# Two-layer transformer forward pass with latent attention, retention, sparse attention and experts

A Trainium2 kernel in Tile, and a series of changes to it. Each change is traced through the code, then its result is given.

The kernel runs 256 tokens of width 1024 through two layers, keeping tokens on the 128 partitions in two chunks and holding the residual stream in `x`. Weights stream by DMA into rotating SBUF tiles, are for most projections split into high and low parts by `unit`, and feed TensorE matmuls whose PSUM tiles come from the tags `s`, `o` and `b`. ScalarE does exponentials, tanh and squares, VectorE does most elementwise work, and GpSimd takes some of the small `rstd` chains. The second layer ends in routed experts that gather up to 64 tokens per expert and accumulate residual and expert outputs in four PSUM tiles `yacc`, with a `tc.If` branch for experts that received more. Tile derives the semaphores from the reads and writes of each tile and gives a tile its slot at its first write.

## The inputs

The reference program's inputs, by name, type and shape:

~~~text
x: float32 [1, 256, 1024]
positions: int32 [1, 256]
ln_mix_pre: float32 [1, 1024]
w_in: float32 [1, 1024, 5824]
lambda_q1: float32 [1, 64]
lambda_k1: float32 [1, 64]
lambda_q2: float32 [1, 64]
lambda_k2: float32 [1, 64]
da_subln: float32 [1, 128]
q_a_norm: float32 [1, 384]
w_uq: float32 [1, 384, 1536]
kv_a_norm: float32 [1, 256]
w_ukv: float32 [1, 256, 2048]
w_proj_a: float32 [1, 1024, 1024]
w_proj_b: float32 [1, 1024, 1024]
w_o: float32 [1, 1024, 1024]
ln_mix_post: float32 [1, 1024]
ln_ffn_pre: float32 [1, 1024]
w_ffn_gate: float32 [1, 1024, 2816]
w_ffn_up: float32 [1, 1024, 2816]
w_ffn_down: float32 [1, 2816, 1024]
ln_ffn_post: float32 [1, 1024]
c_2: float32 [1, 1024]
w_ada_2: float32 [1, 1024, 6144]
b_ada_2: float32 [1, 6144]
norm_mix_g_2: float32 [1, 1024]
w_in_2: float32 [1, 1024, 4296]
ret_gn_g_2: float32 [1, 1024]
dsa_kv_norm_g_2: float32 [1, 128]
w_dsa_kv_up_2: float32 [1, 128, 128]
rel_bias_2: float32 [32, 8]
w_ret_out_2: float32 [1, 1024, 1024]
w_dsa_out_2: float32 [1, 512, 1024]
w_gate_2: float32 [1, 1024, 2048]
b_gate_2: float32 [1, 2048]
w_o_2: float32 [1, 1024, 1024]
norm_ffn_g_2: float32 [1, 1024]
w_group_router_2: float32 [1, 1024, 4]
b_group_router_2: float32 [1, 4]
w_expert_router_2: float32 [1, 1024, 16]
b_expert_router_2: float32 [1, 16]
w_exp_gate_2: float32 [1, 16, 1024, 256]
w_exp_up_2: float32 [1, 16, 1024, 256]
w_exp_down_2: float32 [1, 16, 256, 1024]
norm_final_g_2: float32 [1024]
~~~

## The kernel

This version passes the check below. Parts that the changes do not touch are left out, as marked.

~~~python
import math
import numpy as np
import concourse.bass as bass
import concourse.tile as tile
from concourse import mybir
F32 = mybir.dt.float32
F32R = mybir.dt.float32r
BF16 = mybir.dt.bfloat16
I32 = mybir.dt.int32
AF = mybir.ActivationFunctionType
ALU = mybir.AluOpType
AX = mybir.AxisListType
T = 256
D = 1024
FF = 2816
EPS = 1e-6
ADA_FFN = 4
RSQRT_MAGIC = 1597463007.0 - 2.0 ** 22 - 2.0 ** 31
GN_EPS = 1e-5
NEG = -1e30
ROPE_INV = np.array(
    [1065353216, 1061157137, 1058010522, 1054337179, 1050798235, 1047712803, 1043732615, 1040747895,
# ... lines 23 to 26 left out
CP = {}
def _const_pack():
    cols = []
    def put(name, a):
        a = np.asarray(a, np.float32)
        CP[name] = (sum(c.shape[1] for c in cols), a.shape[1])
        cols.append(a)
    p = np.arange(128)
    put("before", p[:, None] < p[None, :])
    put("iota64", np.tile(np.arange(1, 65), (128, 1)))
    put("inv", np.tile(ROPE_INV, (128, 1)))
# ... lines 38 to 42 left out
    put("desc4", np.tile(4.0 - np.arange(4), (128, 1)))
    put("desc16", np.tile(16.0 - np.arange(16), (128, 1)))
    return np.ascontiguousarray(np.concatenate(cols, 1))
def _decay():
    lg = np.log(1.0 - 2.0 ** (-5.0 - np.arange(8)))
    j = np.arange(128)[:, None]
    i = np.arange(256)[None, :]
    ok = (j // 64) <= (i // 64)
    m = np.exp(lg[:, None, None] * np.abs(i - j)[None]) * ok[None] * 0.125
    return np.ascontiguousarray(m.transpose(1, 0, 2).reshape(128, 2048).astype(np.float32))
def _buckets():
    rel = 256 - np.arange(512)
    n = np.abs(rel)
    nf = np.maximum(n, 1).astype(np.float32)
    large = 8 + (np.log(nf / np.float32(8)) / np.float32(math.log(16.0)) * np.float32(8)).astype(np.int32)
    b = (rel > 0) * 16 + np.where(n < 8, n, np.minimum(large, 15))
    return np.ascontiguousarray((np.arange(32)[:, None] == b[None, :]).astype(np.float32))
CONSTS = {"ident": np.eye(128, dtype=np.float32), "cpack": _const_pack(), "decay": _decay(), "buckets": _buckets()}
COLS = [("c_2", 8), ("ln_mix_pre", 8), ("ln_ffn_pre", 8), ("norm_mix_g_2", 8), ("norm_ffn_g_2", 8),
        ("b_gate_2", 16), ("ret_gn_g_2", 8), ("q_a_norm", 3), ("kv_a_norm", 2), ("da_subln", 1),
        ("dsa_kv_norm_g_2", 1), ("b_ada_2", 48)]
LAMBDAS = ("lambda_q1", "lambda_k1", "lambda_q2", "lambda_k2")
# ... lines 65 to 74 left out
def build(tc, A, out, dbg=None):
    nc = tc.nc
    V, S, G, PE = nc.vector, nc.scalar, nc.gpsimd, nc.tensor
    PSUM = bass.MemoryType.PSUM
    from contextlib import ExitStack
    es = ExitStack()
    def pool(name, bufs, **kw):
        return es.enter_context(tc.tile_pool(name=name, bufs=bufs, **kw))
    def sub(ap, off, dims):
        return bass.AP(tensor=ap.tensor, offset=ap.offset + off, ap=dims)
    with es:
# ... lines 86 to 96 left out
        def B(shape, dt=F32):
            return big.tile(shape, dt, tag="big", name="big")
        class Lazy:
            def __init__(self, shape, dt):
                self.d, self.shape, self.dt = {}, shape, dt
            def __getitem__(self, i):
                if i not in self.d:
                    self.d[i] = B(self.shape, self.dt)
                return self.d[i]
        class Chunks:
            def __init__(self, dt=F32):
                self.t = Lazy([128, 4, 256], dt)
            def __getitem__(self, k):
                return self.t[k // 4][:, k % 4, :]
            def pair(self, j):
                return self.t[j // 2][:, 2 * (j % 2):2 * (j % 2) + 2, :]
        class Rows:
            def __init__(self, dt=F32):
                self.t = Lazy([128, 2, 512], dt)
            def __call__(self, c, n0, n):
                return self.t[n0 // 512][:, c, n0 % 512:n0 % 512 + n]
        def P(which, shape):
            return {"s": ps_s, "o": ps_o, "b": ps_b}[which].tile(shape, F32, tag=which, name=which)
        th = ["d"]
        def small(n, dt=F32):
            tag = f"sm{n}{th[0]}"
            return sm.tile([128, n], dt, tag=tag, name=tag, bufs=16 if th[0] == "a" else 6)
        def T2(shape, dt=F32):
            tag = "t2" + th[0]
            return wk.tile(shape, dt, tag=tag, name=tag, bufs=5 if th[0] == "d" else 3)
        def as_thread(name, f, *a):
            old, th[0] = th[0], name
            f(*a)
            th[0] = old
        def show(name, ap):
            if dbg is not None:
                dbg(name, ap)
        posi = cst.tile([128, 2], I32, name="posi")
        x = cst.tile([128, 2, D], F32, name="x")
        cpk = cst.tile([128, CONSTS["cpack"].shape[1]], F32, name="cpk")
        ident = cst.tile([128, 128], F32, name="ident")
        nc.sync.dma_start(x[:, 0, :], A["x"][0, 0:128, :])
        nc.sync.dma_start(ident, A["ident"])
        def K(name):
            o, n = CP[name]
            return cpk[:, o:o + n]
        COL = {}
# ... lines 144 to 147 left out
        colp = cst.tile([128, r0], F32, name="colp")
        def load_cols():
            prow = T2([128, 128])
            nc.sync.dma_start(prow[:r0, :], A["p_cols"])
            pt = P("b", [128, r0])
            PE.transpose(pt, prow[:r0, :], ident[:r0, :r0])
            V.tensor_copy(colp, pt)
        def col(name, j=0, n=1):
            return colp[:, COL[name] + j:COL[name] + j + n]
        def square_sum(src, n, acc, dim):
            m = 512 if th[0] == "d" else 128
            junk = wk.tile([128, m], BF16, tag="junk" + th[0], name="junk", bufs=1)
            S.activation(junk[:, :n], src, AF.Square, scale=math.sqrt(0.5 / dim), accum_out=acc)
        def rstd(eng, n, eps, a, b=None, scale=1.0):
            h = small(n)
            if b is not None:
                eng.tensor_scalar(h, a, b, 0.5 * eps, op0=ALU.add, op1=ALU.add)
            else:
                eng.tensor_scalar(h, a, scale, 0.5 * eps, op0=ALU.mult, op1=ALU.add)
            y = small(n)
            eng.tensor_scalar(y.bitcast(I32), h.bitcast(I32), -0.5, RSQRT_MAGIC, op0=ALU.mult, op1=ALU.add)
            for _ in range(3):
                t = small(n)
                y2 = small(n)
                if n == 1:
                    eng.tensor_scalar(t, y, y, h, op0=ALU.mult, op1=ALU.mult)
                    eng.tensor_scalar(y2, t, 1.5, y, op0=ALU.subtract, op1=ALU.mult)
                else:
                    t2 = small(n)
                    eng.tensor_tensor(t, y, y, op=ALU.mult)
                    eng.tensor_tensor(t2, t, h, op=ALU.mult)
                    if eng is V:
                        V.scalar_tensor_tensor(y2, t2, 1.5, y, op0=ALU.subtract, op1=ALU.mult)
                    else:
                        t3 = small(n)
                        eng.tensor_scalar(t3, t2, 1.5, None, op0=ALU.subtract)
                        eng.tensor_tensor(y2, t3, y, op=ALU.mult)
                y = y2
            return y
        def split(hi, lo, src):
            S.activation(hi, src, AF.Copy)
            V.tensor_tensor(lo, src, hi.bitcast(F32), op=ALU.subtract)
        def stream(shape, srcs):
            raw = rawp.tile(shape, F32, tag="raw", name="raw")
            for dst, src in srcs(raw):
                nc.sync.dma_start(dst, src)
            return raw
        def unit(raw):
            kc, n = raw.shape[1], raw.shape[2]
            hi = hip.tile([128, kc, n], F32R, tag="hi", name="hi")
            lo = lop.tile([128, kc, n], F32R, tag="lo", name="lo")
            S.activation(hi, raw, AF.Copy)
            m = max(kc // 2, 1)
            for a in range(0, kc, m):
                V.tensor_tensor(lo[:, a:a + m], raw[:, a:a + m], hi[:, a:a + m].bitcast(F32), op=ALU.subtract)
            return hi, lo
        def wslice(w, k0, kc, n0, n):
            return w[k0 * 128:(k0 + kc) * 128, n0:n0 + n].rearrange("(c p) n -> p c n", p=128)
        def mm3(o, a, b, start, stop):
            PE.matmul(o, a[0], b[0], start=start, stop=False)
            PE.matmul(o, a[0], b[1], start=False, stop=False)
            PE.matmul(o, a[1], b[0], start=False, stop=stop)
        def tok_block(act, w, n0, n, kc=8, src=None):
            acc = [P("b", [128, n]) for _ in range(2)]
            for k0 in range(0, kc, 4):
                m = min(4, kc - k0)
                raw = stream([128, m, n], src(k0) if src else lambda r: [(r, wslice(w, k0, m, n0, n))])
                for k1 in range(0, m, 2):
                    ks = range(k1, min(k1 + 2, m))
# ... lines 217 to 222 left out
        def feat_block(act, w, n0, kc=8, src=None):
            raw = stream([128, kc, 256], src or (lambda r: [(r, wslice(w, 0, kc, n0, 256))]))
            acc = P("b", [128, 2, 256])
            for f in range(2):
                u = unit(raw[:, :, f * 128:(f + 1) * 128])
                for k in range(kc):
                    mm3(acc[:, f, :], [b[:, k, :] for b in u], [a[k] for a in act], k == 0, k == kc - 1)
            return acc
        def transposes(dst, srcs):
            for i, s in enumerate(srcs):
                PE.transpose(dst[:, i, :], s, ident)
        def load_row(src, off=0):
            r = B([128, D])
            nc.sync.dma_start(r, sub(src, off, [[0, 128], [1, D]]))
            return r
        def row_rstd(c):
            ss = small(2)
            for h in range(2):
                square_sum(x[:, c, h * 512:(h + 1) * 512], 512, ss[:, h:h + 1], D)
            return rstd(G if c else V, 1, EPS, ss[:, 0:1], ss[:, 1:2])
# ... lines 243 to 276 left out
        def rope(z, cos, sin, n, dst):
            m1 = T2([128, n, 2, 32], F32)
            m2 = T2([128, n, 2, 32], F32)
            part, pitch = z.ap[0], z.ap[-1]
            zz = z.rearrange("p (h s d) -> p h s d", s=2, d=32)
            swp = bass.AP(tensor=z.tensor, offset=z.offset + 32, ap=[z.ap[0], [64, n], [-32, 2], [1, 32]])
            V.tensor_tensor(m1, zz, cos[:, None, None, :].to_broadcast([128, n, 2, 32]), op=ALU.mult)
            V.tensor_tensor(m2, swp, sin.rearrange("p (s d) -> p s d", s=2)[:, None, :, :].to_broadcast([128, n, 2, 32]),
                            op=ALU.mult)
            V.tensor_tensor(dst.rearrange("p (h s d) -> p h s d", s=2, d=32), m1, m2, op=ALU.add)
        def rev(a):
            n = a.ap[-1][1]
            return bass.AP(tensor=a.tensor, offset=a.offset + (n - 1), ap=[a.ap[0], [-1, n]])
        PARTS = ((0, 0, 128), (1, 128, 384))
        mask_q = cst.tile([128, 128], BF16, name="mask_q")
        mask_k = cst.tile([128, 64], BF16, name="mask_k")
# ... lines 293 to 296 left out
        def scores(sc, terms, o):
            for c, a, b in PARTS:
                for i, (q, k) in enumerate(terms):
                    PE.matmul(sc[:, a:b], q[:, c * 128:(c + 1) * 128], k[:, 0:b - a], start=(i == 0), stop=False)
                PE.matmul(sc[:, b - 64:b], mask_q[o:o + 64, :], mask_k[o:o + 64, :], start=False, stop=True)
        def exps(p, sc, mx_nb, s, scale):
            S.activation(p, sc, AF.Exp, bias=mx_nb, scale=scale, accum_out=s)
        def softmax(sc, scale):
            mx, nb, s, r = small(2), small(2), small(2), small(2)
            p = wk.tile([128, 768], F32, tag="p", name="p", bufs=3)
# ... lines 307 to 315 left out
        def probs_T(blocks):
            pt = P("s", [128, 3, 128])
            transposes(pt, blocks)
            t = wk.tile([128, 384], F32, tag="pT", name="pT", bufs=3)
            S.activation(t, pt.rearrange("p a b -> p (a b)"), AF.Copy)
            return t
# ... lines 322 to 334 left out
        nlam = cst.tile([128, 1], F32, name="nlam")
        V.tensor_tensor(nlam, le[:, 1:2], le[:, 0:1], op=ALU.subtract)
        V.tensor_scalar(nlam, nlam, -(0.8 - 0.6), None, op0=ALU.add)
        csil = cst.tile([128, 8], F32, name="csil")
        ct = cst.tile([128, 8], F32, name="ct")
# ... lines 340 to 342 left out
        one1 = cst.tile([128, 128], F32, name="one1")
        V.memset(one1, 1.0)
        modT = cst.tile([128, 6, 8], F32, name="modT")
        def modc(i):
            return modT[:, i, :]
# ... lines 348 to 368 left out
        def mod_cols(v):
            m = mod_m[v]
            pt = P("b", [128, 8])
            for k in range(8):
                PE.matmul(pt[:, k:k + 1], m[:, k * 128:(k + 1) * 128], one1[:, 0:1], start=True, stop=True)
            V.tensor_tensor(modT[:, v, :], pt, col("b_ada_2", v * 8, 8), op=ALU.add)
        ada_gen = ada_steps()
        def ada(n):
            for _ in range(n):
                next(ada_gen, None)
        nc.sync.dma_start(posi, A["p_positions"])
        nc.sync.dma_start(cpk, A["cpack"])
        posf = cst.tile([128, 2], F32, name="posf")
        V.tensor_copy(posf, posi)
        cosb = cst.tile([128, 2, 32], F32, name="cosb")
        sinb = cst.tile([128, 2, 64], F32, name="sinb")
        ang = wk.tile([128, 2, 32], F32, tag="ang", name="ang", bufs=1)
# ... lines 386 to 390 left out
        for off, dst in ((0.25, cosb), (0.0, sinb[:, :, 32:64])):
            kk = wk.tile([128, 2, 32], F32, tag="rk", name="rk", bufs=3)
            V.tensor_scalar(kk, ang, 1.0 / (2 * np.pi), off, op0=ALU.mult, op1=ALU.add)
            k1 = wk.tile([128, 2, 32], F32, tag="rk", name="rk", bufs=3)
            V.tensor_scalar(k1, kk, 12582912.0, None, op0=ALU.add)
            k2 = wk.tile([128, 2, 32], F32, tag="rk2", name="rk2", bufs=1)
            V.tensor_scalar(k2, k1, -12582912.0, None, op0=ALU.add)
            r = ang
            for cc in (C1, C2, C3):
                rn = wk.tile([128, 2, 32], F32, tag="rk", name="rk", bufs=3)
                V.scalar_tensor_tensor(rn, k2, -cc, r, op0=ALU.mult, op1=ALU.add)
                r = rn
            if off:
                r2 = wk.tile([128, 2, 32], F32, tag="rk", name="rk", bufs=3)
                V.tensor_scalar(r2, r, off * 2 * np.pi, None, op0=ALU.add)
                r = r2
            r3 = wk.tile([128, 2, 32], F32, tag="rk", name="rk", bufs=3)
# ... lines 408 to 424 left out
        def qkv(j):
            rope_T(hT, w_in, j * 512, qT.t[j], cos1, sin1)
            rope_T(hT, w_in, 1024 + j * 512, kT.t[j], cos1, sin1)
            acc = tok_block(hT, w_in, 2048 + j * 512, 512)
            for c in range(2):
                S.activation(va(c, j * 512, 512), acc[c], AF.Copy)
        def latent(src, n, c):
            ss = small(1)
            square_sum(src, n, ss, n)
            r = rstd(G if c else V, 1, EPS, ss)
            zn = T2([128, 384], F32)
            V.tensor_scalar(zn[:, :n], src, r, None, op0=ALU.mult)
            return zn
        def latent_T(zn, n, gain, hi, lo, c):
            m = n // 128
            pt = P("b", [128, 4, 128])
            transposes(pt, [zn[:, i * 128:(i + 1) * 128] for i in range(m)])
            f = T2([128, 4, 128], F32)
            for i in range(m):
                V.tensor_scalar(f[:, i, :], pt[:, i, :], gain[:, i:i + 1], None, op0=ALU.mult)
            split(hi[:, 0:m, c * 128:(c + 1) * 128], lo[:, 0:m, c * 128:(c + 1) * 128], f[:, :m, :])
        def heads_T(o2, dst, hp, gain, mul):
            pt = P("s", [128, 4, 128])
            transposes(pt, [o2[:, h, c, :] for h in range(2) for c in range(2)])
            V.tensor_scalar(dst.pair(hp), pt.rearrange("p (h c) t -> p h (c t)", h=2), gain, mul,
                            op0=ALU.mult, op1=ALU.mult)
        def split_chunks(src):
            hi, lo = Chunks(F32R), Chunks(F32R)
            for j in range(4):
                split(hi.pair(j), lo.pair(j), src.pair(j))
            return hi, lo
        da_scale = 64 ** -0.5
        def da_pair(hp):
            po = P("o", [128, 2, 2, 128])
            for hh in range(2):
                h = 2 * hp + hh
                p = wk.tile([128, 2, 384], F32, tag="p", name="p", bufs=3)
                mx, nb, s, r, nr = small(4), small(4), small(4), small(4), small(2)
                for i in range(2):
                    o = i * 64
# ... lines 465 to 477 left out
                                           op0=ALU.mult, op1=ALU.add)
                pT = probs_T([p[:, 0, i * 128:(i + 1) * 128] for i in range(3)])
                vh = [va(c, h * 128, 128) for c in range(2)]
                PE.matmul(po[:, hh, 0, :], pT[:, 0:128], vh[0], start=True, stop=True)
                PE.matmul(po[:, hh, 1, :], pT[:, 128:256], vh[0], start=True, stop=False)
                PE.matmul(po[:, hh, 1, :], pT[:, 256:384], vh[1], start=False, stop=True)
            ss = small(4)
            for i in range(4):
                square_sum(po[:, i // 2, i % 2, :], 128, ss[:, i:i + 1], 128)
            r = rstd(V, 4, EPS, ss)
            o2 = T2([128, 2, 2, 128], F32)
            for i in range(4):
                V.tensor_scalar(o2[:, i // 2, i % 2, :], po[:, i // 2, i % 2, :], r[:, i:i + 1], None, op0=ALU.mult)
            heads_T(o2, oa, hp, col("da_subln"), 0.8)
        def gate(dst, act, w, n0, j, bias=None):
            acc = feat_block(act, w, n0 + j * 256)
            t = dst.pair(j)
            if bias is None:
                S.activation(t, acc, AF.Tanh, scale=0.5)
            else:
                for f in range(2):
                    S.activation(t[:, f, :], acc[:, f, :], AF.Tanh, bias=bias[:, 2 * j + f:2 * j + f + 1], scale=0.5)
        ma, mb = Chunks(), Chunks()
        gates1 = iter([(ma, 3776, j) for j in range(4)] + [(mb, 4800, j) for j in range(4)])
        def gate1():
            dst, n0, j = next(gates1)
            gate(dst, hT, w_in, n0, j)
# ... lines 505 to 510 left out
        latc = [B([128, 3, 256], F32R) for _ in range(2)]
        latk = B([128, 2, 2, 256], F32R)
        acc = tok_block(hT, w_in, 3072, 384)
        zq = [latent(acc[c], 384, c) for c in range(2)]
        acc = tok_block(hT, w_in, 3456, 320)
        for c in range(2):
            latent_T(zq[c], 384, col("q_a_norm", 0, 3), latc[0], latc[1], c)
        krT = cst.tile([128, 256], F32, tag="krT", name="krT")
        krs = T2([128, 2, 2, 64])
        zk = [latent(acc[c][:, 0:256], 256, c) for c in range(2)]
        for c in range(2):
            rope(acc[c][:, 256:320], cos1(c), sin1(c), 1, krs[:, c, 0, :])
            V.tensor_copy(krs[:, c, 1, :], krs[:, c, 0, :])
        gate1()
        for c in range(2):
            latent_T(zk[c], 256, col("kv_a_norm", 0, 2), latk[:, 0], latk[:, 1], c)
        pt = P("b", [128, 2, 128])
        transposes(pt, [krs[:, c].rearrange("p a b -> p (a b)") for c in range(2)])
        V.tensor_copy(krT, pt.rearrange("p c t -> p (c t)"))
        latk = (latk[:, 0], latk[:, 1])
        qn = Chunks()
        qr = B([128, 4, 256])
        w_uq = A["w_uq"][0]
        latq = [[a[:, k, :] for k in range(3)] for a in latc]
        def queries_rope():
            acc = tok_block(latq, None, 0, 512, 3, lambda k0: lambda r: [
                (r[:, k, :].rearrange("p (h d) -> p h d", d=64),
                 w_uq[k * 128:(k + 1) * 128, :].rearrange("p (h d) -> p h d", d=192)[:, :, 128:192]) for k in range(3)])
            rope_T(None, None, 0, qr, cos1, sin1, acc)
        def queries(hp):
            acc = feat_block(latq, None, 0, 3, lambda r: [
                (r[:, :, f * 128:(f + 1) * 128], wslice(w_uq, 0, 3, (2 * hp + f) * 192, 128)) for f in range(2)])
            S.activation(qn.pair(hp), acc, AF.Copy)
# ... lines 544 to 546 left out
        def keys_values(g):
            u = unit(stream([128, 2, 512], lambda r: [(r, wslice(w_ukv, 0, 2, g * 512, 512))]))
            acc = P("b", [128, 2, 256])
            for f in range(2):
                for k in range(2):
                    mm3(acc[:, f, :], [b[:, k, f * 256:f * 256 + 128] for b in u], [a[:, k, :] for a in latk],
                        k == 0, k == 1)
            S.activation(kn.pair(g), acc, AF.Copy)
            acc = P("b", [128, 2, 256])
            for c in range(2):
                for k in range(2):
                    mm3(acc[:, c, :].rearrange("p (h d) -> p h d", d=128),
                        [a[:, k, c * 128:(c + 1) * 128] for a in latk],
                        [b[:, k, :].rearrange("p (h d) -> p h d", d=256)[:, :, 128:256] for b in u],
                        k == 0, k == 1)
            V.tensor_copy(vb.t[g // 2][:, :, g % 2 * 256:g % 2 * 256 + 256], acc)
        ob = Chunks()
        mla_scale = 192 ** -0.5
        def mla_pair(hp):
            po = P("o", [128, 2, 256])
            for hh in range(2):
# ... lines 568 to 572 left out
                vh = [vb(c, h * 128, 128) for c in range(2)]
                PE.matmul(po[:, hh, 0:128], vh[0], pT[:, 0:128], start=True, stop=True)
                PE.matmul(po[:, hh, 128:256], vh[0], pT[:, 128:256], start=True, stop=False)
                PE.matmul(po[:, hh, 128:256], vh[1], pT[:, 256:384], start=False, stop=True)
            S.activation(ob.pair(hp), po, AF.Copy)
        for hp in range(4):
            if hp == 0:
                queries_rope()
                gate1()
            queries(hp)
            keys_values(hp)
            as_thread("a", mla_pair, hp)
            gate1()
            if hp in (1, 2):
                gate1()
        oaT = split_chunks(oa)
        for j in range(4):
            ada(1)
            acc = feat_block(oaT, A["w_proj_a"][0], j * 256)
            V.scalar_tensor_tensor(ma.pair(j), ma.pair(j), 1.0, acc, op0=ALU.add, op1=ALU.mult)
        def out_acc():
            return [[P("s", [128, 512]), P("s", [128, 512])], [P("s", [128, 512]), P("o", [128, 512])]]
        def out_step(acc, act, w, j, k0, nk):
# ... lines 596 to 598 left out
            for i, h in ((0, 0), (0, 1), (1, 0), (1, 1)):
                c, h = (i, h) if last else (h, i)
                for k in range(2):
                    mm3(acc[c][h], [a[:, k, c * 128:(c + 1) * 128] for a in act], [b[:, k, :] for b in us[h]],
                        2 * j + k == k0, 2 * j + k == nk - 1)
        def half_split(m):
            hi = T2([128, 2, 256], F32R)
            lo = T2([128, 2, 256], F32R)
            S.activation(hi, m, AF.Copy, scale=0.5)
            V.scalar_tensor_tensor(lo, m, 0.5, hi.bitcast(F32), op0=ALU.mult, op1=ALU.subtract)
            return hi, lo
        def merge(m, t, acc):
            V.scalar_tensor_tensor(t, t, 1.0, acc, op0=ALU.add, op1=ALU.mult)
            V.tensor_tensor(t, t, m, op=ALU.add)
            return half_split(t)
# ... lines 614 to 616 left out
        for j in range(5):
            if j < 4:
                ada(2)
                acc = feat_block(obT, A["w_proj_b"][0], j * 256)
                cur = merge(ma.pair(j), mb.pair(j), acc)
            if prev is not None:
                out_step(oacc, prev, A["w_o"][0], j - 1, 0, 8)
            prev = cur
# ... lines 625 to 629 left out
        for j in range(12):
            if j < 11:
                g = feat_block(hT, A["w_ffn_gate"][0], j * 256)
                t = T2([128, 2, 256], F32)
                S.activation(t, g, AF.Tanh, scale=0.5)
                V.scalar_tensor_tensor(t, t, 1.0, g, op0=ALU.add, op1=ALU.mult)
                u = feat_block(hT, A["w_ffn_up"][0], j * 256)
# ... lines 637 to 654 left out
        gain2 = cst.tile([128, 8], F32, name="gain2")
        V.scalar_tensor_tensor(gain2, modc(4), 1.0, col("norm_ffn_g_2", 0, 8), op0=ALU.add, op1=ALU.mult)
        wr = cst.tile([128, 8, 20], F32, name="wr")
        nc.sync.dma_start(wr, A["p_router"])
        br = cst.tile([128, 20], F32, name="br")
# ... lines 660 to 667 left out
        rb = cst.tile([32, 8], F32, name="rb")
# ... lines 669 to 675 left out
        dtv = dram.tile([8, 512], F32, name="dtv")
# ... lines 677 to 681 left out
        ikT = cst.tile([128, 256], F32, tag="krT", name="ikT")
        lkT = cst.tile([128, 256], F32, name="lkT")
        iw = cst.tile([128, 2, 8], F32, name="iw")
# ... lines 685 to 697 left out
        wkv = cst.tile([128, 2, 128], F32, name="wkv")
# ... lines 699 to 703 left out
        dkT = cst.tile([128, 256], F32, name="dkT")
# ... lines 705 to 708 left out
        dv = cst.tile([128, 2, 64], F32, name="dv")
# ... lines 710 to 715 left out
        isc = wk.tile([128, 384], F32, tag="lg", name="isc")
        def index_scores(h):
# ... lines 718 to 722 left out
            rl = wk.tile([128, 384], F32, tag="pT", name="pT", bufs=3)
# ... lines 724 to 735 left out
        smask = wk.tile([128, 384], F32, tag="smask", name="smask", bufs=1)
        def topk_steps():
            for r in range(8):
                for c, a, b in PARTS:
                    m8 = wk.tile([128, 8], F32, tag="m8", name="m8", bufs=4)
# ... lines 741 to 760 left out
        def ret_gate(hp):
            acc = feat_block(uT, w_in2, 2048 + hp * 256)
            t = T2([128, 2, 256], F32)
            S.activation(t, acc, AF.Tanh, scale=0.5)
            srgs[hp] = wk.tile([128, 2, 256], F32, tag="srg", name="srg")
            V.scalar_tensor_tensor(srgs[hp], t, 1.0, acc, op0=ALU.add, op1=ALU.mult)
        def ret_pair(hp):
            srg = srgs[hp]
            po = P("o", [128, 2, 2, 128])
            for hh in range(2):
# ... lines 771 to 773 left out
                q, k = rq[hp][o:o + 64], rk[hp][o:o + 64]
                PE.matmul(sc[:, 0:256], k[:, 0:128], q, start=True, stop=True)
                PE.matmul(sc[:, 256:384], k[:, 128:256], q[:, 128:256], start=True, stop=True)
                pT = wk.tile([128, 384], F32, tag="pT", name="pT", bufs=3)
                V.tensor_tensor(pT[:, 0:256], sc[:, 0:256], dec[h], op=ALU.mult)
                V.tensor_tensor(pT[:, 256:384], sc[:, 256:384], dec[h][:, 0:128], op=ALU.mult)
                vh = [rv(c, h * 128, 128) for c in range(2)]
                PE.matmul(po[:, hh, 0, :], pT[:, 0:128], vh[0], start=True, stop=True)
                PE.matmul(po[:, hh, 1, :], pT[:, 128:256], vh[0], start=True, stop=False)
                PE.matmul(po[:, hh, 1, :], pT[:, 256:384], vh[1], start=False, stop=True)
            mv = sm.tile([128, 4, 2], F32, tag="mv", name="mv")
            for i in range(4):
                st = small(6)
                V.bn_stats(st, po[:, i // 2, i % 2, :])
                V.bn_aggr(mv[:, i, :], st)
            r = rstd(V, 4, GN_EPS, mv[:, :, 1], scale=0.5)
            o2 = T2([128, 2, 2, 128], F32)
            for i in range(4):
                V.tensor_scalar(o2[:, i // 2, i % 2, :], po[:, i // 2, i % 2, :], mv[:, i, 0:1], r[:, i:i + 1],
                                op0=ALU.subtract, op1=ALU.mult)
            pt = P("s", [128, 4, 128])
            transposes(pt, [o2[:, h, c, :] for h in range(2) for c in range(2)])
            f = T2([128, 2, 256], F32)
            for hh in range(2):
                h = 2 * hp + hh
                V.scalar_tensor_tensor(f[:, hh, :], pt[:, 2 * hh:2 * hh + 2, :].rearrange("p a b -> p (a b)"),
                                       col("ret_gn_g_2", h), srg[:, hh, :], op0=ALU.mult, op1=ALU.mult)
            hi, lo = reT[0].pair(hp), reT[1].pair(hp)
            S.activation(hi, f, AF.Copy, scale=0.5)
            V.scalar_tensor_tensor(lo, f, 0.5, hi.bitcast(F32), op0=ALU.mult, op1=ALU.subtract)
        for j in range(2):
            acc = tok_block(uT, w_in2, 1024 + j * 512, 512)
# ... lines 806 to 824 left out
        def dsa_pair(hp):
            po = P("o", [128, 256])
            for hh in range(2):
                h = 2 * hp + hh
                o = hh * 64
                sc = P("s", [128, 384])
                PE.matmul(sc[:, 0:128], dq[hp][o:o + 64, 0:128], dkT[o:o + 64, 128:256], start=True, stop=True)
                PE.matmul(sc[:, 128:384], dq[hp][o:o + 64, 128:256], dkT[o:o + 64, :], start=True, stop=True)
                lg = wk.tile([128, 384], F32, tag="lg", name="lg")
                V.scalar_tensor_tensor(lg, sc, 0.125, tz[hp][:, hh, :], op0=ALU.mult, op1=ALU.add)
                pT = probs_T(softmax(lg, 1.0))
                PE.matmul(po[o:o + 64, 0:128], dv[:, 1, :], pT[:, 0:128], start=True, stop=True)
                PE.matmul(po[o:o + 64, 128:256], dv[:, 0, :], pT[:, 128:256], start=True, stop=False)
                PE.matmul(po[o:o + 64, 128:256], dv[:, 1, :], pT[:, 256:384], start=False, stop=True)
            split(odT[0][hp], odT[1][hp], po)
        for hp in range(4):
            as_thread("a", dsa_pair, hp)
        show("odT_hi", odT[0].t[0].bitcast(F32))
        bgh = cst.tile([128, 16], F32, name="bgh")
# ... lines 844 to 851 left out
        for j in range(5):
            if j < 4:
                gate(mb, uT, A["w_gate_2"][0], 1024, j, bgh[:, 8:16])
                acc = feat_block(odT, A["w_dsa_out_2"][0], j * 256, kc=4)
                cur = merge(ma.pair(j), mb.pair(j), acc)
            if prev is not None:
                out_step(oacc, prev, A["w_o_2"][0], j - 1, 0, 8)
            prev = cur
        for c in range(2):
            for h in range(2):
                t = T2([128, 512], F32)
                hs = slice(h * 512, (h + 1) * 512)
                V.tensor_tensor(t, oacc[c][h], g1[:, hs], op=ALU.mult)
                V.tensor_tensor(x[:, c, hs], x[:, c, hs], t, op=ALU.add)
        show("x3", x)
        mk8 = cst.tile([128, 2, 8], F32, name="mk8")
        lg = cst.tile([128, 2, 20], F32, name="lg")
        rr = cst.tile([128, 2], F32, name="rr")
        xh = Rows(F32R)
        xl = Rows(F32R)
        for c in range(2):
            xT = []
            for g in range(2):
                pt = P("b", [128, 4, 128])
                transposes(pt, [x[:, c, (g * 4 + i) * 128:(g * 4 + i + 1) * 128] for i in range(4)])
                t = T2([128, 4, 128])
                if g:
                    S.activation(t, pt, AF.Copy)
                else:
                    V.tensor_copy(t, pt)
                xT.append(t)
            pr = P("b", [128, 20])
            for k in range(8):
                PE.matmul(pr, xT[k // 4][:, k % 4, :], wr[:, k, :], start=(k == 0), stop=(k == 7))
            r = row_rstd(c)
            V.scalar_tensor_tensor(lg[:, c, :], pr, r, br, op0=ALU.mult, op1=ALU.add)
            V.tensor_copy(rr[:, c:c + 1], r)
        show("rlog", lg)
        gl, el = lg[:, :, 0:4], lg[:, :, 4:20]
        def R(name, *shape):
            return cst.tile([128, *shape], F32, name="r_" + name)
        def bc(a, n):
            return a[:, :, None].to_broadcast([128, 2, n])
# ... lines 895 to 914 left out
        pp = P("b", [128, 3, 16])
        PE.matmul(pp[:, 0, :], K("before"), sel[:, 0, :], start=True, stop=True)
        PE.matmul(pp[:, 1, :], one1, sel[:, 0, :], start=True, stop=False)
        PE.matmul(pp[:, 1, :], K("before"), sel[:, 1, :], start=False, stop=True)
        slot = R("slot", 2, 16)
        V.scalar_tensor_tensor(slot, pp[:, 0:2, :], 1.0, sel, op0=ALU.add, op1=ALU.mult)
        def hots(q):
            t = wk.tile([128, 2, 256], F32R, tag="srg", name="hot")
            V.tensor_tensor(t.rearrange("p c (e s) -> p c e s", e=4),
                            K("iota64")[:, None, None, :].to_broadcast([128, 2, 4, 64]),
                            slot[:, :, 4 * q:4 * q + 4, None].to_broadcast([128, 2, 4, 64]), op=ALU.is_equal)
            return t
        for c in range(2):
            for g in range(2):
                gs = slice(g * 512, (g + 1) * 512)
                S.activation(xh(c, g * 512, 512), x[:, c, gs], AF.Identity, scale=rr[:, c:c + 1])
                V.scalar_tensor_tensor(xl(c, g * 512, 512), x[:, c, gs], rr[:, c:c + 1],
                                       xh(c, g * 512, 512).bitcast(F32), op0=ALU.mult, op1=ALU.subtract)
        def gather(hot):
            xg = [B([128, 4, 256]) for _ in range(2)]
            for k2 in range(4):
                pt = P("b", [128, 2, 256])
                for k in range(2 * k2, 2 * k2 + 2):
                    i = 0
                    for c in range(2):
                        for xs in (xh, xl):
                            PE.matmul(pt[:, k % 2, :], xs(c, k * 128, 128), hot[:, c, :], start=(i == 0), stop=(i == 3))
                            i += 1
                    dst = xg[k // 4][:, k % 4, :]
                    if k % 2:
                        S.activation(dst, pt[:, 1, :], AF.Identity, bias=modc(3)[:, k:k + 1], scale=gain2[:, k:k + 1])
                    else:
                        V.tensor_scalar(dst, pt[:, 0, :], gain2[:, k:k + 1], modc(3)[:, k:k + 1],
                                        op0=ALU.mult, op1=ALU.add)
            return xg
        wg, wu, wd = A["w_exp_gate_2"][0], A["w_exp_up_2"][0], A["w_exp_down_2"][0]
        def expert_in(e):
            if e % 2 == 0:
                ts = [(rawp.tile([128, 4, 512], F32, tag="raw", name="raw"), 0, 4),
                      (hip.tile([128, 2, 512], F32, tag="hi", name="hi"), 4, 2),
                      (lop.tile([128, 2, 512], F32, tag="lo", name="lo"), 6, 2)]
            else:
                ts = [(B([128, 2, 512]), k, 2) for k in range(0, 8, 2)]
            for t, k0, n in ts:
                nc.sync.dma_start(t[:, :, 0:256], wslice(wg[e], k0, n, 0, 256))
                nc.sync.dma_start(t[:, :, 256:512], wslice(wu[e], k0, n, 0, 256))
            return [t[:, k, :] for t, k0, n in ts for k in range(n)]
        def expert_out(e):
            ts = []
            for i in range(2):
                t = B([128, D])
                nc.sync.dma_start(t, wd[e][i * 128:(i + 1) * 128, :])
                ts.append(t)
            return ts
        def gated(pu, dst, scalar):
            t = wk.tile([128, 256], F32, tag="pT", name="pT", bufs=3)
            S.activation(t, pu[:, 0:256], AF.Tanh, scale=0.5)
            t2 = wk.tile([128, 256], F32, tag="pT", name="pT", bufs=3)
            V.scalar_tensor_tensor(t2, t, 1.0, pu[:, 0:256], op0=ALU.add, op1=ALU.mult)
            V.scalar_tensor_tensor(dst, t2, scalar, pu[:, 256:512], op0=ALU.mult, op1=ALU.mult)
        yacc = out_acc()
        gsh = cst.tile([128, 8], F32, name="gsh")
        gt = R("gt", 2, 16)
        def gates():
            gd, ge, gs, ex, ds = R("gd", 2, 4), R("ge", 2, 4), R("gs", 2), R("ex", 2, 16), R("ds", 2)
            V.tensor_tensor(gd, gl, bc(gmx, 4), op=ALU.subtract)
            S.activation(ge, gd, AF.Exp)
            V.tensor_reduce(gs, ge, axis=AX.X, op=ALU.add)
            V.tensor_tensor(ex, e1, bc(m8[:, :, 0], 16), op=ALU.subtract)
            S.activation(ex, ex, AF.Exp)
            V.tensor_tensor(ex, ex, sel, op=ALU.mult)
# ... lines 986 to 990 left out
        def slots_out(q, hot):
# ... lines 992 to 1002 left out
            hotT = wk.tile([128, 2, 256], F32R, tag="t2a", name="hotT", bufs=3)
            V.tensor_copy(hotT, pt.rearrange("p (i c) t -> p i (c t)", i=2))
            return hotT
        def weights(p):
            return [expert_in(2 * p + i) for i in range(2)], [expert_out(2 * p + i) for i in range(2)]
# ... lines 1008 to 1015 left out
        def experts_out(p, pu, wdn, hotT):
            hid = wk.tile([128, 256], F32, tag="pT", name="pT", bufs=3)
# ... lines 1018 to 1020 left out
            hT2 = wk.tile([128, 2, 128], F32, tag="pT", name="pT", bufs=3)
            V.tensor_copy(hT2, pt)
            ys = []
            for h in range(2):
# ... lines 1025 to 1033 left out
                yl = wk.tile([128, 512], F32R, tag="p", name="yl", bufs=3)
                split(yh, yl, y)
                ys.append((yh, yl))
            for c in range(2):
                for h in range(2):
                    for i in range(2):
                        PE.matmul(yacc[c][h], hotT[:, p % 2, c * 128:(c + 1) * 128], ys[h][i],
                                  start=False, stop=(p == 7 and i == 1))
        hot = hots(0)
        xg = gather(hot)
        gates()
        for c in range(2):
            for h in range(2):
                PE.matmul(yacc[c][h], ident, x[:, c, h * 512:(h + 1) * 512], start=True, stop=False)
        hotT = slots_out(0, hot)
        prev = None
        for p in range(9):
            if p < 8:
                win, wdn = weights(p)
                cur = (p, experts_in(p, xg, win), wdn, hotT)
                if p % 2 and p < 7:
                    hot = hots(p // 2 + 1)
                    xg = gather(hot)
                    hotT = slots_out(p // 2 + 1, hot)
            if prev is not None:
                experts_out(*prev)
            prev = cur
        PE.matmul(pp[:, 2, :], one1, sel[:, 0, :], start=True, stop=False)
        PE.matmul(pp[:, 2, :], one1, sel[:, 1, :], start=False, stop=True)
        cmax = R("cmax", 1)
        V.tensor_reduce(cmax, pp[:, 2, :], axis=AX.X, op=ALU.max)
        cnt = cst.tile([128, 1], I32, name="cnt")
        V.tensor_copy(cnt, cmax)
        rv_ = nc.values_load(cnt[0:1, 0:1], skip_runtime_bounds_check_because="it is only compared")
        with tc.If(rv_ > 64):
            rest = R("rest", 2, 16)
# ... lines 1070 to 1072 left out
                for g in range(2):
                    xn = T2([128, 512])
                    V.tensor_scalar(xn, x[:, c, g * 512:(g + 1) * 512], rr[:, c:c + 1], None, op0=ALU.mult)
                    pt = P("b", [128, 4, 128])
                    transposes(pt, [xn[:, i * 128:(i + 1) * 128] for i in range(4)])
                    for i in range(4):
                        k = g * 4 + i
                        V.tensor_scalar(u2[k][:, c * 128:(c + 1) * 128], pt[:, i, :], gain2[:, k:k + 1],
                                        modc(3)[:, k:k + 1], op0=ALU.mult, op1=ALU.add)
            for c in range(2):
                for h in range(2):
                    V.tensor_copy(x[:, c, h * 512:(h + 1) * 512], yacc[c][h])
            for e in range(16):
                win = expert_in(e)
                wdn = expert_out(e)
                for t in wdn:
                    V.tensor_tensor(t, t, g2, op=ALU.mult)
                for c in range(2):
                    pu = P("b", [128, 512])
                    for k in range(8):
                        PE.matmul(pu, u2[k][:, c * 128:(c + 1) * 128], win[k], start=(k == 0), stop=(k == 7))
                    hid = wk.tile([128, 256], F32, tag="pT", name="pT", bufs=3)
                    gated(pu, hid, rest[:, c, e:e + 1])
                    pt = P("b", [128, 2, 128])
                    transposes(pt, [hid[:, i * 128:(i + 1) * 128] for i in range(2)])
                    hT2 = wk.tile([128, 2, 128], F32, tag="pT", name="pT", bufs=3)
                    V.tensor_copy(hT2, pt)
                    for h in range(2):
                        hs = slice(h * 512, (h + 1) * 512)
                        py = P("b", [128, 512])
                        for k in range(2):
                            PE.matmul(py, hT2[:, k, :], wdn[k][:, hs], start=(k == 0), stop=(k == 1))
                        V.tensor_tensor(x[:, c, hs], x[:, c, hs], py, op=ALU.add)
            for c in range(2):
                for h in range(2):
                    PE.matmul(yacc[c][h], ident, x[:, c, h * 512:(h + 1) * 512], start=True, stop=True)
        fin = load_row(A["norm_final_g_2"])
        for c in range(2):
            ss = small(2)
            for h in range(2):
                square_sum(yacc[c][h], 512, ss[:, h:h + 1], D)
            r = rstd(G if c else V, 1, EPS, ss[:, 0:1], ss[:, 1:2])
            for h in range(2):
                hs = slice(h * 512, (h + 1) * 512)
                yo = T2([128, 512])
                V.scalar_tensor_tensor(yo, yacc[c][h], r, fin[:, hs], op0=ALU.mult, op1=ALU.mult)
                nc.sync.dma_start(out[0, c * 128:(c + 1) * 128, hs], yo)
_INS = ['x', 'ln_mix_pre', 'w_in', 'w_uq', 'w_ukv', 'w_proj_a', 'w_proj_b', 'w_o', 'ln_mix_post', 'ln_ffn_pre',
        'w_ffn_gate', 'w_ffn_up', 'w_ffn_down', 'ln_ffn_post', 'w_ada_2', 'b_ada_2', 'norm_mix_g_2', 'w_in_2',
        'w_dsa_kv_up_2', 'rel_bias_2', 'w_ret_out_2', 'w_dsa_out_2', 'w_gate_2', 'w_o_2', 'w_exp_gate_2',
        'w_exp_up_2', 'w_exp_down_2', 'norm_final_g_2']
def kernel(**inputs):
    import concourse.bacc as bacc
    from concourse.bass_utils import run_bass_kernel_spmd
    nc = bacc.Bacc("TRN2", target_bir_lowering=False, num_devices=1)
    arrays, aps = {}, {}
    given = dict({n: inputs[n] for n in _INS}, **pack(inputs), **CONSTS)
    for name, a in given.items():
        a = np.ascontiguousarray(a)
        arrays["in_" + name] = a
        aps[name] = nc.dram_tensor("in_" + name, a.shape, mybir.dt.from_np(a.dtype), kind="ExternalInput").ap()
    out = nc.dram_tensor("out_0", (1, T, D), F32, kind="ExternalOutput").ap()
# ... lines 1135 to 1139 left out
~~~

## The check

Each version is built for the chip and then run in the instruction-level simulator with its race detector on. The run must end, and the outputs must be finite and agree with the reference within bounds. A version can fail by a data race (a PSUM bank conflict among them), a semaphore race, a deadlock, NaN or inf, wrong values, a read of memory that it has not written, or a refusal by the build. The simulator fills memory that was never written with NaN and refuses most reads of bytes that still belong to an earlier tile. Tile gives a tile its slot at its first write; tiles of one tag take their slots in the order in which the code first writes them, while other ready work may be reordered; a deadlock over slots is found when the kernel is built.

## Change 1, to the kernel above

~~~diff
--- before.py
+++ after.py
@@ -173,15 +173,11 @@
                     eng.tensor_scalar(t, y, y, h, op0=ALU.mult, op1=ALU.mult)
                     eng.tensor_scalar(y2, t, 1.5, y, op0=ALU.subtract, op1=ALU.mult)
                 else:
-                    t2 = small(n)
+                    t2, t3 = small(n), small(n)
                     eng.tensor_tensor(t, y, y, op=ALU.mult)
                     eng.tensor_tensor(t2, t, h, op=ALU.mult)
-                    if eng is V:
-                        V.scalar_tensor_tensor(y2, t2, 1.5, y, op0=ALU.subtract, op1=ALU.mult)
-                    else:
-                        t3 = small(n)
-                        eng.tensor_scalar(t3, t2, 1.5, None, op0=ALU.subtract)
-                        eng.tensor_tensor(y2, t3, y, op=ALU.mult)
+                    eng.tensor_scalar(t3, t2, 1.5, None, op0=ALU.subtract)
+                    eng.tensor_tensor(y2, t3, y, op=ALU.mult)
                 y = y2
             return y
         def split(hi, lo, src):
@@ -484,7 +480,7 @@
             ss = small(4)
             for i in range(4):
                 square_sum(po[:, i // 2, i % 2, :], 128, ss[:, i:i + 1], 128)
-            r = rstd(V, 4, EPS, ss)
+            r = rstd(G, 4, EPS, ss)
             o2 = T2([128, 2, 2, 128], F32)
             for i in range(4):
                 V.tensor_scalar(o2[:, i // 2, i % 2, :], po[:, i // 2, i % 2, :], r[:, i:i + 1], None, op0=ALU.mult)
@@ -517,10 +513,11 @@
             latent_T(zq[c], 384, col("q_a_norm", 0, 3), latc[0], latc[1], c)
         krT = cst.tile([128, 256], F32, tag="krT", name="krT")
         krs = T2([128, 2, 2, 64])
-        zk = [latent(acc[c][:, 0:256], 256, c) for c in range(2)]
+        zk = []
         for c in range(2):
             rope(acc[c][:, 256:320], cos1(c), sin1(c), 1, krs[:, c, 0, :])
             V.tensor_copy(krs[:, c, 1, :], krs[:, c, 0, :])
+            zk.append(latent(acc[c][:, 0:256], 256, c))
         gate1()
         for c in range(2):
             latent_T(zk[c], 256, col("kv_a_norm", 0, 2), latk[:, 0], latk[:, 1], c)
@@ -583,7 +580,7 @@
             keys_values(hp)
             as_thread("a", mla_pair, hp)
             gate1()
-            if hp in (1, 2):
+            if hp == 2:
                 gate1()
         oaT = split_chunks(oa)
         for j in range(4):
@@ -786,7 +783,7 @@
                 st = small(6)
                 V.bn_stats(st, po[:, i // 2, i % 2, :])
                 V.bn_aggr(mv[:, i, :], st)
-            r = rstd(V, 4, GN_EPS, mv[:, :, 1], scale=0.5)
+            r = rstd(G, 4, GN_EPS, mv[:, :, 1], scale=0.5)
             o2 = T2([128, 2, 2, 128], F32)
             for i in range(4):
                 V.tensor_scalar(o2[:, i // 2, i % 2, :], po[:, i // 2, i % 2, :], mv[:, i, 0:1], r[:, i:i + 1],
@@ -1079,9 +1076,6 @@
                         k = g * 4 + i
                         V.tensor_scalar(u2[k][:, c * 128:(c + 1) * 128], pt[:, i, :], gain2[:, k:k + 1],
                                         modc(3)[:, k:k + 1], op0=ALU.mult, op1=ALU.add)
-            for c in range(2):
-                for h in range(2):
-                    V.tensor_copy(x[:, c, h * 512:(h + 1) * 512], yacc[c][h])
             for e in range(16):
                 win = expert_in(e)
                 wdn = expert_out(e)
@@ -1098,14 +1092,9 @@
                     hT2 = wk.tile([128, 2, 128], F32, tag="pT", name="pT", bufs=3)
                     V.tensor_copy(hT2, pt)
                     for h in range(2):
-                        hs = slice(h * 512, (h + 1) * 512)
-                        py = P("b", [128, 512])
                         for k in range(2):
-                            PE.matmul(py, hT2[:, k, :], wdn[k][:, hs], start=(k == 0), stop=(k == 1))
-                        V.tensor_tensor(x[:, c, hs], x[:, c, hs], py, op=ALU.add)
-            for c in range(2):
-                for h in range(2):
-                    PE.matmul(yacc[c][h], ident, x[:, c, h * 512:(h + 1) * 512], start=True, stop=True)
+                            PE.matmul(yacc[c][h], hT2[:, k, :], wdn[k][:, h * 512:(h + 1) * 512],
+                                      start=False, stop=(k == 1))
         fin = load_row(A["norm_final_g_2"])
         for c in range(2):
             ss = small(2)
~~~

The change puts the four-column `rstd` calls on `G` with separate subtract and multiply, interleaves `rope` with `latent`, calls `gate1` at one fewer step, and accumulates overflow experts directly into `yacc`. Two things are to be checked: whether every pair of `ma` and `mb` is written before `merge` reads it, and whether `yacc` keeps its sums and written-bits for the `start=False` matmuls in the branch.

`gates1` holds eight entries, four for `ma` and then four for `mb`, and each `gate1()` takes one through `next(gates1)`. The kernel above prints one call before the `zk` transposes, one under `if hp == 0:`, four after `mla_pair` and two under `if hp in (1, 2):`. Those eight empty the iterator, and a ninth would raise StopIteration. With `if hp == 2:` there are seven, so the entry of `mb` with `j` equal to 3 is never taken.

`mb.pair(3)` is chunks 2 and 3 of the second tile of `mb`. That tile takes its slot of tag `big` when `mb.pair(2)` writes chunks 0 and 1. At `j` equal to 3, `cur = merge(ma.pair(j), mb.pair(j), acc)` reads chunks 2 and 3 as `t`. Those bytes still belong to the slot's earlier tile, and the simulator refuses the read.

The four `yacc` tiles get `start=True` only from the `ident` matmuls and `start=False` afterwards, so their written-bits stay set. The branch comes after the refused read.

Verdict: it reads memory that it has not written, or goes out of bounds.

Result: the version read memory that it had not written, or went out of bounds.

~~~text
RuntimeError: Attempt to read data for sbuf tensor big_2638 (id: 516) accessed memory that's potentially conflicting with
  - big_1061 (line 98, 
~~~

## Change 2, to the kernel above

~~~diff
--- before.py
+++ after.py
@@ -173,15 +173,11 @@
                     eng.tensor_scalar(t, y, y, h, op0=ALU.mult, op1=ALU.mult)
                     eng.tensor_scalar(y2, t, 1.5, y, op0=ALU.subtract, op1=ALU.mult)
                 else:
-                    t2 = small(n)
+                    t2, t3 = small(n), small(n)
                     eng.tensor_tensor(t, y, y, op=ALU.mult)
                     eng.tensor_tensor(t2, t, h, op=ALU.mult)
-                    if eng is V:
-                        V.scalar_tensor_tensor(y2, t2, 1.5, y, op0=ALU.subtract, op1=ALU.mult)
-                    else:
-                        t3 = small(n)
-                        eng.tensor_scalar(t3, t2, 1.5, None, op0=ALU.subtract)
-                        eng.tensor_tensor(y2, t3, y, op=ALU.mult)
+                    eng.tensor_scalar(t3, t2, 1.5, None, op0=ALU.subtract)
+                    eng.tensor_tensor(y2, t3, y, op=ALU.mult)
                 y = y2
             return y
         def split(hi, lo, src):
@@ -484,7 +480,7 @@
             ss = small(4)
             for i in range(4):
                 square_sum(po[:, i // 2, i % 2, :], 128, ss[:, i:i + 1], 128)
-            r = rstd(V, 4, EPS, ss)
+            r = rstd(G, 4, EPS, ss)
             o2 = T2([128, 2, 2, 128], F32)
             for i in range(4):
                 V.tensor_scalar(o2[:, i // 2, i % 2, :], po[:, i // 2, i % 2, :], r[:, i:i + 1], None, op0=ALU.mult)
@@ -786,7 +782,7 @@
                 st = small(6)
                 V.bn_stats(st, po[:, i // 2, i % 2, :])
                 V.bn_aggr(mv[:, i, :], st)
-            r = rstd(V, 4, GN_EPS, mv[:, :, 1], scale=0.5)
+            r = rstd(G, 4, GN_EPS, mv[:, :, 1], scale=0.5)
             o2 = T2([128, 2, 2, 128], F32)
             for i in range(4):
                 V.tensor_scalar(o2[:, i // 2, i % 2, :], po[:, i // 2, i % 2, :], mv[:, i, 0:1], r[:, i:i + 1],
~~~

The change gives the multi-column path of `rstd` one subtract-then-multiply form for every engine, and moves the calls in `da_pair` and `ret_pair` from `V` to `G`. Two things are to be checked: whether the `small` tiles live at once, `t3` included, fit the slots of their tag, and whether every operand that `rstd` now hands to `G` lies in SBUF.

`small` gives a tag 6 slots, or 16 in thread `a`. In a Newton step `t` is written from `y`, `t2` from `t` and `h`, `t3` from `t2`, and `y2` from `t3` and `y`. A tile takes its slot at its first write, so `y2` holds nothing until the step's last instruction. When `t2` is written, `h`, `y`, `t` and `t2` are live; `t` then ends, `t3` replaces it, and `y2` comes as `t2` ends. Four tiles fit in six slots. In `da_pair` the tiles `mx`, `nb`, `s` and the first `r` share the tag, but no line after `ss` is filled reads them, and `ss` itself is last read when `h` is written. The value is still `t2` minus 1.5, times `y`.

The Trainium skill, on the page "PSUM — Partial Sum Buffer", states that GpSimd cannot access PSUM. In `da_pair` the PSUM tile `po` is read by `S` in `square_sum`, which fills `ss = small(4)`. In `ret_pair` `V.bn_stats` reads `po`, and `mv` is a tile of pool `sm`. `row_rstd(1)` already hands `G` tiles of `sm`. `G` therefore sees only SBUF, and the later reads of `po` with `r` stay on `V`.

Verdict: it passes the check.

Result: the version passed the check.

## Change 3, on top of change 2

~~~diff
--- before.py
+++ after.py
@@ -1094,14 +1094,9 @@
                     hT2 = wk.tile([128, 2, 128], F32, tag="pT", name="pT", bufs=3)
                     V.tensor_copy(hT2, pt)
                     for h in range(2):
-                        hs = slice(h * 512, (h + 1) * 512)
-                        py = P("b", [128, 512])
                         for k in range(2):
-                            PE.matmul(py, hT2[:, k, :], wdn[k][:, hs], start=(k == 0), stop=(k == 1))
-                        V.tensor_tensor(x[:, c, hs], x[:, c, hs], py, op=ALU.add)
-            for c in range(2):
-                for h in range(2):
-                    PE.matmul(yacc[c][h], ident, x[:, c, h * 512:(h + 1) * 512], start=True, stop=True)
+                            PE.matmul(yacc[c][h], hT2[:, k, :], wdn[k][:, h * 512:(h + 1) * 512],
+                                      start=False, stop=(k == 1))
         fin = load_row(A["norm_final_g_2"])
         for c in range(2):
             ss = small(2)
~~~

The change makes the down-projection matmuls in the `tc.If` branch accumulate straight into `yacc`, dropping `py`, the adds into `x` and the closing `ident` matmuls. Two things are to be checked: whether the final `square_sum` finds every contribution in `yacc` exactly once, and whether the written-bits of the `yacc` banks are still set when the `start=False` matmuls arrive.

Each of the four `yacc` blocks starts with one `ident` matmul of `x` with `start=True`. `experts_out` runs for `p` from 0 to 7 and adds two `start=False` matmuls per block, 16 in all. The branch now adds 16 experts times two `k`, which is 32 per block, from the same `wdn` already scaled by `g2`. `V.tensor_copy(x[:, c, h * 512:(h + 1) * 512], yacc[c][h])` only reads `yacc`, and nothing sends `x` back into it. Each contribution is in the bank once when `square_sum(yacc[c][h], 512, ss[:, h:h + 1], D)` reads it.

A `yacc` tile is 512 fp32 columns on 128 partitions, exactly one 2 KiB bank. By the page "PSUM — Partial Sum Buffer" of the Trainium skill, only TensorE changes written-bits, `first_mm` clears its own bank, and `last_mm` has no effect. The `start=True` matmuls and transposes in the branch go to `pu` and `pt` of tag `b`, in other banks, because `yacc` stays live until the final norm. On the chip the bits remain set and every `start=False` matmul adds.

Verdict: it passes the check.

Result: the version passed the check.

## Change 4, on top of change 3

~~~diff
--- before.py
+++ after.py
@@ -1075,9 +1075,6 @@
                         k = g * 4 + i
                         V.tensor_scalar(u2[k][:, c * 128:(c + 1) * 128], pt[:, i, :], gain2[:, k:k + 1],
                                         modc(3)[:, k:k + 1], op0=ALU.mult, op1=ALU.add)
-            for c in range(2):
-                for h in range(2):
-                    V.tensor_copy(x[:, c, h * 512:(h + 1) * 512], yacc[c][h])
             for e in range(16):
                 win = expert_in(e)
                 wdn = expert_out(e)
~~~

The change deletes the loop in the `tc.If` branch that copies the four `yacc` blocks into `x`. Two things are to be checked: whether no later instruction needs the values that the copy put in `x`, and whether `yacc` by itself holds the residual, the routed experts and the overflow experts when the final norm reads it.

The deleted loop wrote all 1024 columns of both chunks of `x`. In the branch, `V.tensor_scalar(xn, x[:, c, g * 512:(g + 1) * 512], rr[:, c:c + 1], None, op0=ALU.mult)` stands before the loop and needs the old `x`. After it, the expert loop reads `u2`, `win`, `wdn` and `rest`, while `expert_in` and `expert_out` load from DRAM. The final norm reads `yacc`, `r` and `fin`. In the version it starts from, no later line reads `x`, so the copied values had no reader.

Per block, `yacc` receives one `ident` matmul with `start=True`, 16 matmuls from `experts_out`, and 32 more with `start=False` when the branch runs. Tile keeps two writes to the same bytes of one tile in the order of the code, and the Trainium skill's page "TensorE: Matmul & The Clock Gate" states that matmuls start and complete in program order, so the residual lands first. The copy was a read by `V`, which neither added to a sum nor changed a written-bit. `V.scalar_tensor_tensor(yo, yacc[c][h], r, fin[:, hs], op0=ALU.mult, op1=ALU.mult)` still keeps all four tiles live to the end and finds the complete sum.

Verdict: it passes the check.

Result: the version passed the check.
